# A change to a kernel

A Trainium2 kernel in Tile for eight cores. Each change is traced through the code before it is run; then its result is given, and at the end why.

## The inputs

From the reference program:

~~~python
D_MODEL = 1024
BATCH = 1
SEQ = 256
DEPTH = 1
POOL_WIDTH = 512
POOL_WINDOWS = (2, 4, 8, 16)
POOL_GROUPS = len(POOL_WINDOWS)
POOL_GROUP_WIDTH = POOL_WIDTH // POOL_GROUPS
N_HEADS = 8
HEAD_DIM = 64
ATTN_WIDTH = N_HEADS * HEAD_DIM
N_IDX_HEADS = 4
IDX_DIM = 64
IDX_SCALE = (IDX_DIM ** -0.5) * (N_IDX_HEADS ** -0.5)
ATTN_SCALE = HEAD_DIM ** -0.5
TOPK_MAX = 256
Q_BLOCK = 128
REL_BUCKETS = 32
REL_MAX_DIST = 128
N_BRANCHES = 2
N_EXPERTS = 32
TOP_K_EXPERTS = 4
D_FF = D_MODEL
SWIGLU_LIMIT = 7.0
SWIGLU_ALPHA = 1.702
RMS_EPS = 1e-5
NEG_BIG = -1e30
SPLIT_SIZES = (POOL_WIDTH, ATTN_WIDTH, ATTN_WIDTH, ATTN_WIDTH,
               N_IDX_HEADS * IDX_DIM, IDX_DIM, N_IDX_HEADS, N_BRANCHES * D_MODEL)
D_IN = sum(SPLIT_SIZES)
kernel_name = "hybrid_pool_dsa_gated_moe_block"
_drawn_inputs = setup_float32
def setup_float32(seed: int = 0) -> dict:
    key = jax.random.key(0)
    ks = jax.random.split(key, 20)
    f32 = jnp.float32
    nrm = lambda k, shape, sc: jax.random.normal(k, shape, f32) * sc
    return {
        "x": nrm(ks[0], (BATCH, SEQ, D_MODEL), 1.0),
        "mix_norm": 1.0 + nrm(ks[1], (DEPTH, D_MODEL), 0.02),
        "w_in": nrm(ks[2], (DEPTH, D_MODEL, D_IN), D_MODEL ** -0.5),
        "pool_w": nrm(ks[3], (DEPTH, POOL_GROUPS, POOL_GROUP_WIDTH, POOL_GROUP_WIDTH), POOL_GROUP_WIDTH ** -0.5),
        "pool_scale": 1.0 + nrm(ks[4], (DEPTH, POOL_WIDTH), 0.1),
        "w_branch_pool": nrm(ks[5], (DEPTH, POOL_WIDTH, D_MODEL), POOL_WIDTH ** -0.5),
        "w_branch_attn": nrm(ks[6], (DEPTH, ATTN_WIDTH, D_MODEL), ATTN_WIDTH ** -0.5),
        "rel_bias": nrm(ks[7], (REL_BUCKETS, N_HEADS), 0.5),
        "w_out": nrm(ks[8], (DEPTH, D_MODEL, D_MODEL), D_MODEL ** -0.5),
        "ffn_norm": 1.0 + nrm(ks[9], (DEPTH, D_MODEL), 0.02),
        "w_router": nrm(ks[10], (DEPTH, D_MODEL, N_EXPERTS), D_MODEL ** -0.5),
        "b_router": nrm(ks[11], (DEPTH, N_EXPERTS), 0.01),
        "w1": nrm(ks[12], (DEPTH, N_EXPERTS, D_MODEL, 2 * D_FF), D_MODEL ** -0.5),
        "b1": nrm(ks[13], (DEPTH, N_EXPERTS, 2 * D_FF), 0.01),
        "w2": nrm(ks[14], (DEPTH, N_EXPERTS, D_FF, D_MODEL), D_FF ** -0.5),
        "b2": nrm(ks[15], (DEPTH, N_EXPERTS, D_MODEL), 0.01),
        "final_norm": 1.0 + nrm(ks[16], (D_MODEL,), 0.02),
    }
def setup_float32(seed=0):
    import zlib
    import numpy as np
    out = dict(_drawn_inputs(seed))
    spreads = {}
    factors = {'b1': 8.0, 'b2': 8.0, 'final_norm': 2.854}
    for name, (base, spread) in spreads.items():
        noise = np.random.default_rng([zlib.crc32(name.encode()), seed]).standard_normal(out[name].shape)
        drawn = base * np.exp(spread * noise) if base else spread * noise
        out[name] = __import__('jax').numpy.asarray(drawn.astype(out[name].dtype))
    for name, factor in factors.items():
        out[name] = (out[name] * factor).astype(out[name].dtype)
    return out
def setup_inputs():
    return {k: jnp.asarray(v).astype(jnp.bfloat16) for k, v in setup_float32(0).items()}
~~~

## The kernel

This version passes the check below.

~~~python
import math
from contextlib import ExitStack
import numpy as np
import concourse.bass as bass
from concourse import mybir
from concourse.kernels.custom_comms import mesh
BF = mybir.dt.bfloat16
F16 = mybir.dt.float16
F32 = mybir.dt.float32
ALU = mybir.AluOpType
ACTF = mybir.ActivationFunctionType
AX = mybir.AxisListType
ALL = ("core_a", "core_b", "hbm")
GROUPS = [list(range(8))]
NEG = -1e30
SENT = -3e38
CAP = 64
EPS = 1e-5
NBUF = 56
NBUF2 = 12
INFLIGHT = 4
def input_shard_spec():
    return {
        "pool_w": (None, ("core_a", "core_b"), None, "hbm"),
        "pool_scale": (None, ALL),
        "w_branch_pool": (None, None, ALL),
        "w_branch_attn": (None, None, ALL),
        "rel_bias": (None, ALL),
        "w_out": (None, ALL, None),
        "w1": (None, ALL, None, None),
        "b1": (None, ALL, None),
        "w2": (None, ALL, None, None),
        "b2": (None, ALL, None),
    }
def _bucket(n):
    n = np.maximum(n, 0)
    nf = np.maximum(n, 1).astype(np.float32)
    large = 16 + (np.log(nf / np.float32(16)) / np.float32(math.log(128 / 16)) * np.float32(16)).astype(np.int32)
    return np.where(n < 16, n, np.minimum(large, 31))
def _consts():
    import ml_dtypes
    bf = ml_dtypes.bfloat16
    dist = 255 - np.arange(512)
    onehot = np.zeros((32, 512), np.float32)
    onehot[_bucket(dist), np.arange(512)] = 1.0
    t = np.arange(256)
    pools = []
    for w in (2, 4, 8, 16):
        d = t[None, :] - t[:, None]
        pools.append(((d >= 0) & (d < w)) / np.minimum(t + 1, w)[None, :] - np.eye(256))
    own = np.zeros((8, 128, 2, 2, 16), np.float32)
    fold = np.zeros((8, 16, 2, 2, 16), np.float32)
    for p in range(16):
        for j in range(2):
            for c in range(8):
                own[c, 16 * c + p, j, j, p] = 1.0
            fold[:, p, j, j, p] = 1.0
    i = np.arange(128)
    same = ((i[:, None] // 64 == i[None, :] // 64) & (i[:, None] % 16 == i[None, :] % 16)).astype(np.float32)
    flat = ((i[:, None] // 64 == i[None, :] // 16 % 2) & (i[:, None] % 16 == i[None, :] % 16)).astype(np.float32)
    misc = np.concatenate([fold.reshape(128, 64), same, flat], axis=1)
    return (
        onehot.astype(bf),
        np.stack(pools).astype(np.float16),
        own.reshape(8, 128, 64).astype(bf),
        misc.astype(np.float16),
    )
def kernel(tc, ins, outs):
    nc = tc.nc
    out = outs[0]
    onehot_np, pools_np, own_np, misc_np = _consts()
    onehot_d = nc.inline_tensor(onehot_np, name="c_onehot")
    pools_d = nc.inline_tensor(pools_np, name="c_pools")
    own_d = nc.inline_tensor(own_np, name="c_own")
    misc_d = nc.inline_tensor(misc_np, name="c_misc")
    skew_d = nc.dram_tensor("skew_scratch", [1, 512], BF)
    w_in = ins["w_in"][0]
    w_in_k = w_in.rearrange("(k p) c -> p k c", p=128)
    pid = nc.sync.partition_id()
    pid_v = nc.vector.partition_id()
    pg = pid // 2
    streams = (f"s{i}" for i in range(16))
    es = ExitStack()
    sb = es.enter_context(tc.tile_pool(name="sb", bufs=1))
    wp = es.enter_context(tc.tile_pool(name="wp", bufs=NBUF))
    mm = ExitStack()
    ea = ExitStack()
    A = ea.enter_context(tc.tile_pool(name="A", bufs=1))
    ps = mm.enter_context(tc.tile_pool(name="ps", bufs=1, space=bass.MemoryType.PSUM))
    def psum(name, tag, shape, dt=F32):
        return ps.tile(shape, dt, name=name, tag=tag)
    ld = nc.sync.dma_start
    gg = A.tile([16, 128], BF, name="gg")
    nc.scalar.dma_start(gg[0:8, :], ins["mix_norm"][0].rearrange("(k p) -> k p", p=128))
    nc.scalar.dma_start(gg[8:16, :], ins["ffn_norm"][0].rearrange("(k p) -> k p", p=128))
    xt = A.tile([128, 2, 1024], BF, name="xt")
    for t in range(2):
        ld(xt[:, t, :], ins["x"][0, t * 128 : (t + 1) * 128, :])
    relb = A.tile([32, 1], BF, name="relb")
    ld(relb[:], ins["rel_bias"][:, :])
    widx = A.tile([128, 8, 324], BF, name="widx")
    ld(widx[:], w_in_k[:, :, 2048:2372])
    oneh = A.tile([32, 512], BF, name="oneh")
    ld(oneh[:], onehot_d[:, :])
    wqkv = A.tile([128, 8, 3, 64], BF, name="wqkv")
    for j in (0, 1):
        ld(wqkv[:, :, j, :], w_in_k[:, :, bass.ds(pid * 64 + (512 + 512 * j), 64)])
    own = A.tile([128, 64], BF, name="own")
    ld(own[:], own_d[bass.ds(pid, 1), :, :].rearrange("o p m -> p (o m)"))
    ld(wqkv[:, :, 2, :], w_in_k[:, :, bass.ds(pid * 64 + 1536, 64)])
    psc = A.tile([128, 1], BF, name="psc")
    ld(psc[0:64, :], ins["pool_scale"][0].rearrange("(p o) -> p o", o=1))
    wpool = A.tile([128, 8, 128], BF, name="wpool")
    ld(wpool[:], w_in_k[:, :, bass.ds(pg * 128, 128)])
    gq = sb.tile([4, 2, 256], BF, name="gq")
    ld(gq[:, 0, :], ins["ffn_norm"][0].rearrange("(q f) -> q f", q=4))
    ld(gq[:, 1, :], ins["final_norm"][:].rearrange("(q f) -> q f", q=4))
    wgate = A.tile([128, 8, 2, 128], BF, name="wgate")
    ld(wgate[:, :, 0, :], w_in_k[:, :, bass.ds(pid * 128 + 2372, 128)])
    apool = A.tile([128, 2, 256], F16, name="apool")
    ld(apool[:], pools_d[bass.ds(pg, 1), :, :].rearrange("o (s p) t -> p (o s) t", p=128))
    poolw = A.tile([128, 64], BF, name="poolw")
    ld(poolw[:], ins["pool_w"][0, 0])
    ld(wgate[:, :, 1, :], w_in_k[:, :, bass.ds(pid * 128 + 3396, 128)])
    br = sb.tile([1, 32], BF, name="br")
    ld(br[:], ins["b_router"][0:1, :])
    wbr = sb.tile([128, 2, 4, 128], BF, name="wbr")
    ld(wbr[:, 1], ins["w_branch_pool"][0].rearrange("(q b) d -> q b d", b=4))
    ld(wbr[:, 0], ins["w_branch_attn"][0].rearrange("(q b) d -> q b d", b=4))
    misc = sb.tile([128, 320], F16, name="misc")
    ld(misc[:], misc_d[:, :])
    wout = sb.tile([128, 1024], BF, name="wout")
    ld(wout[:], ins["w_out"][0])
    wr = sb.tile([128, 8, 32], BF, name="wr")
    ld(wr[:], ins["w_router"][0].rearrange("(k p) e -> p k e", p=128))
    bb = sb.tile([128, 2048], BF, name="bb")
    b1s, b2s = bb[0:4, :], bb[32:36, 0:1024]
    ld(b1s, ins["b1"][0])
    ld(b2s, ins["b2"][0])
    last = []
    def load_piece(n, src):
        second = NBUF <= len(last) < NBUF + NBUF2
        t = (wp2[0] if second else wp).tile([128, 1024], BF, name="wch", tag="wch2" if second else "wch")
        view = t[:] if n is None else t[:].rearrange("p (j d) -> p j d", j=n)
        i_ = nc.sync.dma_start(view, src)
        if len(last) >= INFLIGHT:
            tc.add_manual_dep(
                i_.ins,
                last[-INFLIGHT].ins.name,
                mybir.DependencyInfo(mybir.DependencyClass.Sync, mybir.DependencyReason.DATA),
                reason="pace",
            )
        last.append(i_)
        return view
    wp2 = []
    w1c, w2c = [], []
    def load_expert(e):
        w1c.append(
            [[load_piece(None, ins["w1"][0, e, 128 * k : 128 * k + 128, 1024 * i : 1024 * i + 1024]) for k in range(8)] for i in range(2)]
        )
        w2v = ins["w2"][0, e].rearrange("(h f p) d -> h p f d", h=2, p=128)
        w2c.append(
            [[[load_piece(4, w2v[h][:, :, 512 * c + 256 * qq : 512 * c + 256 * qq + 256]) for c in range(2)] for h in range(2)] for qq in range(2)]
        )
    mhalf = sb.tile([128, 2], F32, name="mhalf")
    nc.gpsimd.memset(mhalf[:], -0.5)
    identf = sb.tile([128, 128], F32, name="identf")
    nc.gpsimd.memset(identf[:], 1.0)
    nc.gpsimd.affine_select(identf[:], identf[:], [[-1, 128]], ALU.is_equal, 0.0, base=0, channel_multiplier=1)
    identb = A.tile([128, 128], BF, name="identb")
    identh = sb.tile([128, 128], F16, name="identh")
    nc.vector.tensor_copy(identb[:], identf[:])
    nc.vector.tensor_copy(identh[:], identf[:])
    cneg = A.tile([128, 2, 256], F32, name="cneg")
    nc.gpsimd.memset(cneg[:], 0.0)
    for t in range(2):
        nc.gpsimd.affine_select(cneg[:, t, :], cneg[:, t, :], [[-1, 256]], ALU.is_ge, NEG, base=128 * t, channel_multiplier=1)
    onesh = sb.tile([128, 128], F16, name="onesh")
    nc.gpsimd.memset(onesh[:], 1.0)
    utri = sb.tile([128, 128], F16, name="utri")
    nc.gpsimd.affine_select(utri[:], onesh[:], [[1, 128]], ALU.is_gt, 0.0, base=0, channel_multiplier=-1)
    iota = sb.tile([128, CAP], F32, name="iota")
    nc.gpsimd.iota(iota[:], [[1, CAP]], base=0, channel_multiplier=0, allow_small_or_imprecise_dtypes=True)
    sel = sb.tile([4, 4, 64], BF, name="sel")
    nc.gpsimd.memset(sel[:], 1.0)
    nc.gpsimd.affine_select(sel[:], sel[:], [[-1, 4], [0, 64]], ALU.is_equal, 0.0, base=0, channel_multiplier=1)
    eq = sb.tile([4, 2, 4, 16], BF, name="eq")
    nc.gpsimd.memset(eq[:], 1.0)
    nc.gpsimd.affine_select(eq[:], eq[:], [[0, 2], [-1, 4], [0, 16]], ALU.is_equal, 0.0, base=0, channel_multiplier=1)
    ones1 = sb.tile([1, 32], F32, name="ones1")
    nc.gpsimd.memset(ones1[:], 1.0)
    warm = A.tile([1, 1], F32, name="warm")
    nc.scalar.activation(warm[:], mhalf[0:1, 0:1], ACTF.Exp)
    def rsqrt(dst, src):
        n, w = src.shape
        nc.gpsimd.tensor_scalar(dst[:], src[:], EPS, None, ALU.add)
        nc.gpsimd.tensor_tensor(dst[:], dst[:], mhalf[0:n, 0:w], ALU.pow)
    PE = mybir.EngineType.PE
    order = ExitStack()
    order.enter_context(tc.manual_schedule(engines={PE}))
    dummy = A.tile([128, 256], BF, name="dummy")
    nc.vector.memset(dummy[:], 0.0)
    spin = psum("spin", "bk6", [128, 256])
    def keep_busy(n, dst):
        for _ in range(n):
            nc.tensor.matmul(dst, dummy[:, 0:128], dummy[:], start=True, stop=True, skip_group_check=True)
    keep_busy(8, spin[:])
    gT_ps = psum("gT_ps", "bk2", [128, 16], BF)
    nc.tensor.transpose(gT_ps[:], gg[:], identb[0:16, 0:16])
    gT = sb.tile([128, 16], F32, name="gT")
    nc.vector.tensor_copy(gT[:], gT_ps[:])
    xhi = A.tile([128, 8, 256], F16, name="xhi")
    xlo = A.tile([128, 8, 256], F16, name="xlo")
    ss = A.tile([128, 2], F32, name="ss")
    rstd = sb.tile([128, 2], F32, name="rstd")
    xgs = []
    for t in range(2):
        pT = psum(f"pT{t}", f"bk{t}", [128, 8, 128], BF)
        for k in range(8):
            nc.tensor.transpose(pT[:, k, :], xt[:, t, 128 * k : 128 * k + 128], identb[:])
        for h in range(2):
            sl = slice(4 * h, 4 * h + 4)
            xg = A.tile([128, 4, 128], F32, name=f"xg{t}{h}")
            nc.vector.tensor_tensor(xg[:], pT[:, sl], gT[:, 4 * h : 4 * h + 4].unsqueeze(2).to_broadcast([128, 4, 128]), ALU.mult)
            nc.scalar.copy(xhi[:, sl, 128 * t : 128 * t + 128], xg[:])
            xgs.append((t, h, sl, xg))
    for t, h, sl, xg in xgs:
        hi = xhi[:, sl, 128 * t : 128 * t + 128]
        (nc.gpsimd if h else nc.vector).tensor_tensor(xlo[:, sl, 128 * t : 128 * t + 128], xg[:], hi, ALU.subtract)
    for t in range(2):
        junk = A.tile([128, 1024], BF, name=f"junk{t}", tag="junk")
        nc.scalar.activation(junk[:], xt[:, t, :], ACTF.Square, scale=1.0 / 32, accum_out=ss[:, t : t + 1])
    rsqrt(rstd, ss)
    def proj(pst, w, src=None, first=True, last=True):
        src = xhi if src is None else src
        for k in range(8):
            for o, w_ in zip(pst, w):
                nc.tensor.matmul(o, w_(k), src[:, k, :], start=(first and k == 0), stop=(last and k == 7), skip_group_check=True)
    qi = A.tile([128, 2, 256], F32, name="qi")
    ki = A.tile([128, 256], F32, name="ki")
    pk = psum("pk", "bk3", [128, 256])
    pq = [psum(f"pq{h}", f"bk{4 + h}", [128, 256]) for h in range(2)]
    idx = [([pk[0:64, :], pk[64:128, :]], [lambda k: widx[:, k, 256:320]] * 2)]
    for h in range(2):
        idx.append(([pq[h][:]], [lambda k, h=h: widx[:, k, 128 * h : 128 * h + 128]]))
    for pst, w in idx:
        proj(pst, w, xhi, True, False)
    rr_ps = psum("rr_ps", "bk7", [128, 512])
    nc.tensor.matmul(rr_ps[0:1, :], relb[:], oneh[:], start=True, stop=True)
    for pst, w in idx:
        proj(pst, w, xlo, False, True)
    rbc_ps = psum("rbc_ps", "bk2", [128, 256])
    for t in range(2):
        nc.tensor.matmul(rbc_ps[:, 128 * t : 128 * t + 128], rstd[:, t : t + 1].to_broadcast([128, 128]), identf[:], start=True, stop=True)
    rbc = A.tile([128, 256], F32, name="rbc")
    nc.scalar.copy(rbc[:], rbc_ps[:])
    nc.vector.tensor_tensor(ki[:], pk[:], rbc[:], ALU.mult)
    for h in range(2):
        nc.scalar.copy(qi[:, h, :], pq[h][:])
    wi = A.tile([128, 2, 4], F32, name="wi")
    pw = psum("pwi", "bk6", [128, 2, 4])
    for t in range(2):
        for i, src in enumerate((xhi, xlo)):
            for k in range(8):
                nc.tensor.matmul(pw[:, t, :], src[:, k, 128 * t : 128 * t + 128], widx[:, k, 320:324], start=(i + k == 0), stop=(i == 1 and k == 7))
    nc.vector.tensor_copy(wi[:], pw[:])
    score = []
    for t in (1, 0):
        S = 128 * (t + 1)
        banks = [psum(f"sc{t}_{j}", f"bk{(0 if t else 2) + j}", [128, 2, 256]) for j in range(2)]
        for h in range(4):
            j, i = h % 2, h // 2
            nc.tensor.matmul(
                banks[j][:, i, 0:S],
                qi[64 * j : 64 * j + 64, i, 128 * t : 128 * t + 128],
                ki[64 * j : 64 * j + 64, 0:S],
                start=True,
                stop=True,
                skip_group_check=True,
            )
        acc = cneg[:, t, 0:S]
        for h in range(4):
            j, i = h % 2, h // 2
            r = A.tile([128, 256], F32, name=f"relu{t}{h}", tag=f"relu{h}")
            nc.scalar.activation(r[:, 0:S], banks[j][:, i, 0:S], ACTF.Relu)
            a = A.tile([128, 256], F32, name=f"acc{t}{h}", tag=f"acc{t}{h % 2}")
            nc.vector.scalar_tensor_tensor(a[:, 0:S], r[:, 0:S], wi[:, t, h : h + 1], acc, ALU.mult, ALU.add)
            acc = a[:, 0:S]
        score.append((t, S, acc))
    order.close()
    rr = A.tile([1, 512], BF, name="rr")
    nc.scalar.copy(rr[:], rr_ps[0:1, :])
    nc.gpsimd.dma_start(skew_d[:], rr[:])
    hank = A.tile([128, 2, 256], BF, name="hank")
    for t in range(2):
        whole = skew_d[:]
        nc.gpsimd.dma_start(hank[:, t, :], bass.AP(tensor=whole.tensor, offset=whole.offset + 128 - 128 * t, ap=[[1, 128], [1, 256]]))
    flip = A.tile([128, 128], BF, name="flip")
    nc.gpsimd.memset(flip[:], 1.0)
    nc.gpsimd.affine_select(flip[:], flip[:], [[1, 128]], ALU.is_equal, 0.0, base=-127, channel_multiplier=1)
    qT = A.tile([64, 256], F16, name="qT")
    kT = A.tile([64, 256], F16, name="kT")
    pqk = psum("pqk", "bk4", [128, 256])
    pk2 = psum("pk2", "bk5", [128, 256])
    proj([pqk[0:64, :]], [lambda k: wqkv[:, k, 0, :]])
    proj([pk2[0:64, :]], [lambda k: wqkv[:, k, 1, :]])
    nc.vector.scalar_tensor_tensor(qT[:], pqk[0:64, :], 0.125, rbc[0:64, :], ALU.mult, ALU.mult)
    nc.vector.tensor_tensor(kT[:], pk2[0:64, :], rbc[0:64, :], ALU.mult)
    v = A.tile([128, 2, 64], F16, name="v")
    u = A.tile([128, 2, 128], F16, name="u")
    for t in range(2):
        pt = psum(f"ptok{t}", f"bk{6 + t}", [128, 192])
        for k in range(8):
            nc.tensor.matmul(pt[:, 0:64], xhi[:, k, 128 * t : 128 * t + 128], wqkv[:, k, 2, :], start=(k == 0), stop=(k == 7), skip_group_check=True)
            nc.tensor.matmul(pt[:, 64:192], xhi[:, k, 128 * t : 128 * t + 128], wpool[:, k, :], start=False, stop=(k == 7), skip_group_check=True)
        nc.scalar.mul(v[:, t, :], pt[:, 0:64], rstd[:, t : t + 1])
        nc.scalar.mul(u[:, t, :], pt[:, 64:192], rstd[:, t : t + 1])
    sg = sb.tile([128, 2, 256], F32, name="sg")
    for b in range(2):
        p = psum(f"pg{b}", f"bk{6 + b}", [128, 256])
        proj([p[:]], [lambda k, b=b: wgate[:, k, b, :]])
        zg = A.tile([128, 256], F32, name=f"zg{b}")
        nc.vector.tensor_tensor(zg[:], p[:], rbc[:], ALU.mult)
        nc.scalar.activation(sg[:, b, :], zg[:], ACTF.Tanh, scale=0.5)
        nc.gpsimd.tensor_scalar(sg[:, b, :], sg[:, b, :], 0.5, 0.5, ALU.mult, ALU.add)
    mine_p = sb.tile([64, 256], F16, name="mine_p")
    mine_a = sb.tile([64, 256], F16, name="mine_a")
    pp = psum("pp", "bk5", [128, 256])
    nc.tensor.matmul(pp[:], u[:, 0, :], apool[:, 0, :], start=True, stop=False)
    nc.tensor.matmul(pp[:], u[:, 1, :], apool[:, 1, :], start=False, stop=True)
    pooled = A.tile([128, 256], F16, name="pooled")
    nc.scalar.copy(pooled[:], pp[:])
    pm = psum("pm", "bk6", [128, 256])
    nc.tensor.matmul(pm[0:64, :], poolw[:], pooled[:], start=True, stop=True)
    pscf = A.tile([128, 1], F32, name="pscf")
    nc.gpsimd.tensor_copy(pscf[0:64, :], psc[0:64, :])
    nc.scalar.mul(mine_p[:], pm[0:64, :], pscf[0:64, 0:1])
    every = sb.tile([128, 2, 4, 256], F16, name="every")
    def exchange_channels(i, mine):
        mesh.tile_mesh_allgather_device(
            tc, every[:, i], mine[:], "R (a b) f -> S (R a) b f", sizes={"a": 16, "b": 4}, replica_groups=GROUPS, stream=next(streams)
        )
    exchange_channels(1, mine_p)
    fold = misc[:, 0:64].rearrange("p (j m) -> p j m", j=2)
    ownv = own[:].rearrange("p (j m) -> p j m", j=2)
    def fold_rows(pz, land, extra, paired=False):
        for j in range(2):
            for t in range(2):
                for q2 in range(2):
                    m = 2 * t + q2
                    q = 2 * q2 + j
                    if land is None:
                        l, rows = ownv[:, j, :], extra[:, t, 256 * q : 256 * q + 256]
                    elif paired:
                        l, rows = fold[:, j, :], land[:, j, t, q2, :]
                    else:
                        l, rows = fold[:, j, :], land[:, t, 256 * q : 256 * q + 256]
                    nc.tensor.matmul(
                        pz[32 * m : 32 * m + 32, :], l, rows, start=(land is None and j == 0), stop=(j == 1), skip_group_check=True, tile_position=(0, 32 * m)
                    )
    po_ = psum("pown", "bk5", [128, 256])
    fold_rows(po_, None, xt)
    xown = sb.tile([128, 256], F32, name="xown")
    nc.scalar.copy(xown[:], po_[:])
    lgb = []
    for t, S, _ in score:
        pl = psum(f"pl{t}", f"bk{7 if t else 4}", [128, 256])
        nc.tensor.matmul(pl[:, 0:S], qT[:, 128 * t : 128 * t + 128], kT[:, 0:S], start=True, stop=False)
        nc.tensor.matmul(pl[:, 0:S], flip[:], hank[:, t, 0:S], start=False, stop=True)
        l = A.tile([128, 256], F32, name=f"lgb{t}")
        nc.vector.tensor_tensor(l[:, 0:S], pl[:, 0:S], cneg[:, t, 0:S], ALU.add)
        lgb.append(l)
    for (t, S, work), l in zip(score, lgb):
        m8 = A.tile([128, 8], F32, name=f"m8_{t}")
        for r in range(8):
            nc.vector.max(m8[:], work)
            nc.vector.match_replace(work, m8[:], work, SENT)
        l2 = A.tile([128, 256], F32, name=f"l2_{t}", tag=f"relu{2 * t}")
        nc.vector.tensor_scalar(l2[:, 0:S], work, SENT, NEG, ALU.not_equal, ALU.mult)
        m = A.tile([128, 1], F32, name=f"m_{t}")
        l3 = A.tile([128, 256], F32, name=f"l3_{t}", tag=f"relu{2 * t + 1}")
        nc.vector.tensor_tensor_reduce(l3[:, 0:S], l2[:, 0:S], l[:, 0:S], 1.0, SENT, ALU.add, ALU.max, m[:])
        nc.vector.tensor_scalar(m[:], m[:], -1.0, None, ALU.mult)
        p = A.tile([128, 256], F16, name=f"p_{t}")
        den = A.tile([128, 1], F32, name=f"den_{t}")
        nc.scalar.activation(p[:, 0:S], l3[:, 0:S], ACTF.Exp, bias=m[:], accum_out=den[:])
        nc.vector.reciprocal(den[:], den[:])
        nc.vector.tensor_scalar(p[:, 0:S], p[:, 0:S], den[:], None, ALU.mult)
        pTp = psum(f"pTp{t}", f"bk{0 + t}", [128, 2, 128], F16)
        pTs = A.tile([128, 2, 128], F16, name=f"pTs{t}")
        for c in range(t + 1):
            nc.tensor.transpose(pTp[:, c, :], p[:, 128 * c : 128 * c + 128], identh[:])
        nc.scalar.copy(pTs[:, 0 : t + 1, :], pTp[:, 0 : t + 1, :])
        po = psum(f"po{t}", f"bk{2 + t}", [128, 128])
        for c in range(t + 1):
            nc.tensor.matmul(po[0:64, :], v[:, c, :], pTs[:, c, :], start=(c == 0), stop=(c == t))
        nc.scalar.copy(mine_a[:, 128 * t : 128 * t + 128], po[0:64, :])
    exchange_channels(0, mine_a)
    ea.close()
    B = es.enter_context(tc.tile_pool(name="B", bufs=1, reuse_waits="tile"))
    wp2.append(es.enter_context(tc.tile_pool(name="wp2", bufs=NBUF2, reuse_waits="tile")))
    same = B.tile([128, 2, 128], F32, name="same")
    nc.gpsimd.tensor_copy(same[:].rearrange("p a m -> p (a m)"), misc[:, 64:320])
    gq_ps = psum("gq_ps", "bk6", [128, 2, 256])
    nc.tensor.matmul(gq_ps[:].rearrange("p a f -> p (a f)"), eq[:].rearrange("q t r p -> q (t r p)"), gq[:].rearrange("q a f -> q (a f)"), start=True, stop=True)
    gl = B.tile([128, 2, 256], F32, name="gl")
    nc.scalar.copy(gl[:], gq_ps[:])
    wrf = B.tile([128, 8, 32], F32, name="wrf")
    nc.gpsimd.tensor_copy(wrf[:], wr[:])
    brf = B.tile([1, 32], F32, name="brf")
    nc.gpsimd.tensor_copy(brf[:], br[:])
    brb_ps = psum("brb_ps", "bk7", [128, 32])
    nc.tensor.matmul(brb_ps[0:32, :], ones1[:], brf[:], start=True, stop=True)
    brb = B.tile([32, 32], F32, name="brb")
    nc.scalar.copy(brb[:], brb_ps[0:32, :])
    yp = psum("yp", "bk5", [128, 256])
    ya = psum("ya", "bk6", [128, 256])
    for i, y_ in ((1, yp), (0, ya)):
        for b in range(4):
            nc.tensor.matmul(y_[:], wbr[:, i, b, :], every[:, i, b, :], start=(b == 0), stop=(b == 3))
    m0 = B.tile([128, 256], F32, name="m0")
    m1 = B.tile([128, 256], F32, name="m1")
    mg = B.tile([128, 256], F16, name="mg")
    nc.vector.tensor_tensor(m0[:], yp[:], sg[:, 0, :], ALU.mult)
    part = B.tile([128, 2, 1024], F16, name="part", tag="part")
    for t in range(2):
        sl = slice(128 * t, 128 * t + 128)
        nc.vector.tensor_tensor(m1[:, sl], ya[:, sl], sg[:, 1, sl], ALU.mult)
        nc.vector.tensor_tensor(mg[:, sl], m0[:, sl], m1[:, sl], ALU.add)
        for d in range(2):
            po = psum(f"pw{t}{d}", f"bk{2 * t + d}", [128, 512])
            nc.tensor.matmul(po[:], mg[:, sl], wout[:, 512 * d : 512 * d + 512], start=True, stop=True)
            (nc.vector.tensor_copy if d else nc.scalar.copy)(part[:, t, 512 * d : 512 * d + 512], po[:])
    land = B.tile([128, 2, 1024], F16, name="land", tag="land")
    mesh.tile_mesh_alltoall_device(tc, land[:], part[:], "R (S p) t f -> S (R p) t f", sizes={"p": 16}, replica_groups=GROUPS, stream=next(streams))
    px = psum("px", "bk4", [128, 256])
    nc.tensor.matmul(px[:], identf[:], xown[:], start=True, stop=False, skip_group_check=True)
    fold_rows(px, land, None)
    x1 = B.tile([128, 256], F32, name="x1")
    nc.vector.tensor_copy(x1[:], px[:])
    jk = B.tile([128, 256], F32, name="jk")
    st = B.tile([128, 2], F32, name="st")
    nc.scalar.activation(jk[:], px[:], ACTF.Square, scale=1.0 / 32, accum_out=st[:, 0:1])
    def row_rstd(pst, st, name, n=2):
        for a in range(n):
            nc.tensor.matmul(pst[:, a : a + 1], same[:, a, :], st[:, 0:1], start=True, stop=True)
        r = B.tile([128, 2], F32, name=name)
        nc.vector.tensor_scalar(r[:, 0:n], pst[:, 0:n], EPS, None, ALU.add)
        nc.gpsimd.tensor_tensor(r[:, 0:n], r[:, 0:n], mhalf[:, 0:n], ALU.pow)
        return r
    r1 = row_rstd(psum("s1", "bk5", [128, 2]), st, "r1")
    hT_ps = psum("hT_ps", "bk6", [128, 2, 128])
    hT = B.tile([128, 4, 2, 2, 16], F32, name="hT")
    for c in range(2):
        nc.tensor.transpose(hT_ps[:, c, :], x1[:, 128 * c : 128 * c + 128], identf[:])
        nc.vector.tensor_tensor(
            hT[:, :, c].rearrange("p q t r -> p t q r"),
            hT_ps[:, c, :].rearrange("p (t q r) -> p t q r", t=2, q=4),
            gT[:, 8:16].rearrange("p (q c) -> p c q", c=2)[:, c].unsqueeze(1).unsqueeze(3).to_broadcast([128, 2, 4, 16]),
            ALU.mult,
        )
    rl = psum("rl", "bk7", [128, 32])
    for k in range(8):
        nc.tensor.matmul(rl[0:32, :], hT[:, k // 2, k % 2].rearrange("p t r -> p (t r)"), wrf[:, k, :], start=(k == 0), stop=(k == 7))
    h2 = B.tile([128, 256], F16, name="h2")
    nc.vector.scalar_tensor_tensor(h2[:], x1[:], r1[:, 0:1], gl[:, 0, :], ALU.mult, ALU.mult)
    hall = B.tile([128, 2, 1024], F16, name="hall", tag="hall")
    mesh.tile_mesh_allgather_device(
        tc, hall[:], h2[:], "R (t q p) f -> S (R p) t (q f)", sizes={"t": 2, "q": 4, "p": 16}, replica_groups=GROUPS, stream=next(streams)
    )
    lg = B.tile([32, 40], F32, name="lg")
    nc.gpsimd.memset(lg[:, 32:40], -2e38)
    nc.vector.scalar_tensor_tensor(lg[:, 0:32], rl[0:32, :], r1[0:32, 1:2], brb[:], ALU.mult, ALU.add)
    t8 = B.tile([32, 8], F32, name="t8")
    nc.vector.max(t8[:], lg[:, 0:32])
    ng = B.tile([32, 1], F32, name="ng")
    nc.vector.tensor_scalar(ng[:], t8[:, 0:1], -1.0, None, ALU.mult)
    ex = B.tile([32, 32], F32, name="ex")
    nc.scalar.activation(ex[:], lg[:, 0:32], ACTF.Exp, bias=ng[:])
    lg2 = B.tile([32, 40], F32, name="lg2")
    nc.vector.memset(t8[:, 4:8], -2e38)
    nc.vector.match_replace(lg2[:], t8[:], lg[:], SENT)
    es_ = B.tile([32, 1], F32, name="es")
    nc.vector.scalar_tensor_tensor(ex[:], lg2[:, 0:32], SENT, ex[:], ALU.is_equal, ALU.mult, accum_out=es_[:])
    nc.vector.reciprocal(es_[:], es_[:])
    cmb = B.tile([32, 32], F16, name="cmb")
    nc.vector.tensor_scalar(cmb[:], ex[:], es_[:], None, ALU.mult)
    call = B.tile([128, 2, 32], F16, name="call")
    mesh.tile_mesh_allgather_device(tc, call[:], cmb[:], "R (t p) e -> S (R p) t e", sizes={"t": 2}, replica_groups=GROUPS, stream=next(streams))
    spin2 = psum("spin2", "bk4", [128, 256])
    for _ in range(26):
        nc.tensor.matmul(spin2[:], h2[:, 0:128], h2[:], start=True, stop=True, skip_group_check=True)
    for e in range(4):
        load_expert(e)
    mm.close()
    pe = es.enter_context(tc.tile_pool(name="pe", bufs=1, space=bass.MemoryType.PSUM))
    comb = B.tile([128, 2, 4], F32, name="comb")
    nc.vector.tensor_copy(comb[:], call[:, :, bass.ds(pid_v * 4, 4)])
    half = B.tile([128, 2, 4], F32, name="half")
    nc.gpsimd.tensor_scalar(half[:], comb[:], 0.5, None, ALU.mult)
    mask = B.tile([128, 2, 4], F16, name="mask")
    nc.vector.tensor_scalar(mask[:], comb[:], 0.0, None, ALU.is_gt)
    ppos = pe.tile([128, 2, 4], F32, name="ppos", tag="pa0")
    nc.tensor.matmul(ppos[:, 0, :], utri[:], mask[:, 0, :], start=True, stop=True)
    nc.tensor.matmul(ppos[:, 1, :], onesh[:], mask[:, 0, :], start=True, stop=False)
    nc.tensor.matmul(ppos[:, 1, :], utri[:], mask[:, 1, :], start=False, stop=True)
    pos = B.tile([128, 2, 4], F32, name="pos")
    nc.vector.scalar_tensor_tensor(pos[:], ppos[:], 1.0, mask[:], ALU.add, ALU.mult)
    nc.vector.tensor_scalar(pos[:], pos[:], -1.0, None, ALU.add)
    P = B.tile([128, 2, 4, CAP], F16, name="P")
    PG = B.tile([128, 2, 4, 2, CAP], F16, name="PG")
    for t in range(2):
        nc.vector.tensor_tensor(
            P[:, t],
            iota[:].unsqueeze(1).to_broadcast([128, 4, CAP]),
            pos[:, t, :].unsqueeze(2).to_broadcast([128, 4, CAP]),
            ALU.is_equal,
        )
        for c in range(2):
            nc.gpsimd.tensor_tensor(PG[:, t, :, c, :], P[:, t], half[:, t, :].unsqueeze(2).to_broadcast([128, 4, CAP]), ALU.mult)
    hsel = B.tile([128, 8, 256], F16, name="hsel")
    dtags = ("y0", "y1", "pa1", "pa0")
    for d2 in range(4):
        ph = pe.tile([128, 2, 256], F32, name=f"ph{d2}", tag=dtags[d2])
        for i in range(2):
            d = 2 * d2 + i
            for t in range(2):
                nc.tensor.matmul(
                    ph[:, i, :], hall[:, t, 128 * d : 128 * d + 128], P[:, t].rearrange("p e s -> p (e s)"), start=(t == 0), stop=(t == 1)
                )
        (nc.scalar.copy if d2 % 2 else nc.vector.tensor_copy)(hsel[:, 2 * d2 : 2 * d2 + 2, :], ph[:])
    mo = B.tile([128, 2, 2, 2, 256], F16, name="mo", tag="part")
    land2 = B.tile([128, 2, 2, 2, 256], F16, name="land2", tag="land")
    pa, gs, acts = {}, {}, {}
    def flat(x):
        return x[:].rearrange("p f s -> p (f s)")
    def up_or_gate(e, i):
        p_ = pe.tile([128, 8, 64], F32, name=f"pa{e}{i}", tag=f"pa{i}")
        for f in range(8):
            ff = 8 * i + f
            nc.tensor.matmul(p_[:, f, :], b1s[:, 128 * ff : 128 * ff + 128], sel[:, e, :], start=(f == 0), stop=False, skip_group_check=True)
        for k in range(8):
            for f in range(8):
                nc.tensor.matmul(
                    p_[:, f, :], w1c[e][i][k][:, 128 * f : 128 * f + 128], hsel[:, k, 64 * e : 64 * e + 64], start=False, stop=(k == 7), skip_group_check=True
                )
        if i == 0:
            g_ = B.tile([128, 512], F32, name=f"g_{e}", tag="g_")
            th = B.tile([128, 512], F32, name=f"th{e}", tag="th")
            gs[e] = B.tile([128, 512], F32, name=f"gs{e}", tag="gs", bufs=2)
            nc.vector.tensor_scalar(g_[:], flat(p_), 7.0, None, ALU.min)
            nc.scalar.activation(th[:], g_[:], ACTF.Tanh, scale=0.851)
            nc.vector.scalar_tensor_tensor(gs[e][:], th[:], 1.0, g_[:], ALU.add, ALU.mult)
        else:
            u_ = B.tile([128, 512], F32, name=f"u_{e}", tag="u_")
            acts[e] = B.tile([128, 8, 64], BF, name=f"act{e}", tag="act", bufs=2)
            nc.vector.tensor_scalar(u_[:], flat(p_), 7.0, -7.0, ALU.min, ALU.max)
            nc.vector.scalar_tensor_tensor(flat(acts[e]), u_[:], 1.0, gs[e][:], ALU.add, ALU.mult)
    def down(e):
        for qq in range(2):
            py = pe.tile([128, 256], F32, name=f"py{e}{qq}", tag=f"y{qq}")
            for f in range(8):
                for c in range(2):
                    nc.tensor.matmul(
                        py[64 * c : 64 * c + 64, :], acts[e][:, f, :], w2c[e][qq][f // 4][c][:, f % 4, :], start=(f == 0), stop=(f == 7), skip_group_check=True
                    )
            y = B.tile([128, 256], F16, name=f"y{e}{qq}", tag="ysb", bufs=2)
            nc.scalar.copy(y[:], py[:])
            for t in range(2):
                for c in range(2):
                    dst = acc[t][c][:, 256 * qq : 256 * qq + 256]
                    nc.tensor.matmul(
                        dst, G[64 * c : 64 * c + 64, e, 128 * t : 128 * t + 128], y[64 * c : 64 * c + 64, :], start=False, stop=(e == 3), skip_group_check=True
                    )
                    if e == 3:
                        (nc.vector.tensor_copy if c else nc.scalar.copy)(mo[:, qq, t, c, :], dst)
            if e == 3:
                mesh.tile_mesh_alltoall_device(
                    tc,
                    land2[:, qq].rearrange("p t c f -> p t (c f)"),
                    mo[:, qq].rearrange("p t c f -> p t (c f)"),
                    "R (S p) t f -> S (R p) t f",
                    sizes={"p": 16},
                    replica_groups=GROUPS,
                    stream=next(streams),
                )
    up_or_gate(0, 0)
    G = B.tile([128, 4, 256], F16, name="G")
    cTt = B.tile([128, 256], F16, name="cT")
    cT = cTt[32:36, :]
    for t in range(2):
        pgt = pe.tile([128, 4, 128], F16, name=f"pgt{t}", tag=f"y{t}")
        for e in range(4):
            nc.tensor.transpose(pgt[:, e, :], PG[:, t, e].rearrange("p c s -> p (c s)"), identh[:])
        nc.vector.tensor_copy(G[:, :, 128 * t : 128 * t + 128], pgt[:])
    combh = B.tile([128, 2, 4], F16, name="combh")
    nc.gpsimd.tensor_copy(combh[:], comb[:])
    pctt = pe.tile([128, 256], F16, name="pct", tag="y1")
    pct = pctt[32:36, :]
    for t in range(2):
        nc.tensor.transpose(pct[:, 128 * t : 128 * t + 128], combh[:, t, :], identh[:])
    nc.scalar.copy(cT, pct)
    acc = [[pe.tile([128, 512], F32, name=f"acc{t}{c}", tag=f"o{2 * t + c}") for c in range(2)] for t in range(2)]
    for t in range(2):
        for c in range(2):
            nc.tensor.matmul(acc[t][c][:], cT[:, 128 * t : 128 * t + 128], b2s[:, 512 * c : 512 * c + 512], start=True, stop=False, skip_group_check=True)
    up_or_gate(0, 1)
    for e in range(4):
        if e < 3:
            up_or_gate(e + 1, 0)
        down(e)
        if e < 3:
            up_or_gate(e + 1, 1)
    pz = pe.tile([128, 256], F32, name="pz", tag="pa0")
    nc.tensor.matmul(pz[:], identf[:], x1[:], start=True, stop=False, skip_group_check=True)
    fold_rows(pz, land2, None, paired=True)
    st2 = B.tile([128, 2], F32, name="st2")
    nc.scalar.activation(jk[:], pz[:], ACTF.Square, scale=1.0 / 32, accum_out=st2[:, 0:1])
    r2 = row_rstd(pe.tile([128, 2], F32, name="s2", tag="pa1"), st2, "r2", 1)
    fo = B.tile([128, 256], BF, name="fo")
    nc.vector.scalar_tensor_tensor(fo[:], pz[:], r2[:, 0:1], gl[:, 1, :], ALU.mult, ALU.mult)
    fall = B.tile([128, 2, 1024], BF, name="fall", tag="hall")
    for t in range(2):
        mesh.tile_mesh_allgather_device(
            tc, fall[:, t], fo[64 * t : 64 * t + 64, :], "R (q p) f -> S (R p) (q f)", sizes={"q": 4, "p": 16}, replica_groups=GROUPS, stream=next(streams)
        )
        nc.sync.dma_start(out[0, 128 * t : 128 * t + 128, :], fall[:, t])
    es.close()
~~~

## The check

Each version is built for the chip and then run in the instruction-level simulator with its race detector on. The run must end, and the outputs must be finite and agree with the reference within bounds. A version can fail by a data race, a semaphore race, a deadlock, NaN or inf, wrong values, a read of memory that it has not written, or a refusal by the build. The simulator fills memory that was never written with NaN and refuses most reads of bytes that still belong to an earlier tile. Tile gives a tile its slot at its first write; tiles of one tag take their slots in the order in which the code first writes them, while other ready work may be reordered; a deadlock over slots is found when the kernel is built.

## Change 1, to the kernel above

~~~diff
--- before.py
+++ after.py
@@ -17,7 +17,7 @@
 CAP = 64
 EPS = 1e-5
 NBUF = 56
-NBUF2 = 12
+NBUF2 = 8
 INFLIGHT = 4
 def input_shard_spec():
     return {
@@ -154,10 +154,13 @@
         return view
     wp2 = []
     w1c, w2c = [], []
-    def load_expert(e):
-        w1c.append(
-            [[load_piece(None, ins["w1"][0, e, 128 * k : 128 * k + 128, 1024 * i : 1024 * i + 1024]) for k in range(8)] for i in range(2)]
-        )
+    def load_expert(e, up_only=None):
+        if up_only is not False:
+            w1c.append(
+                [[load_piece(None, ins["w1"][0, e, 128 * k : 128 * k + 128, 1024 * i : 1024 * i + 1024]) for k in range(8)] for i in range(2)]
+            )
+        if up_only:
+            return
         w2v = ins["w2"][0, e].rearrange("(h f p) d -> h p f d", h=2, p=128)
         w2c.append(
             [[[load_piece(4, w2v[h][:, :, 512 * c + 256 * qq : 512 * c + 256 * qq + 256]) for c in range(2)] for h in range(2)] for qq in range(2)]
@@ -181,9 +184,6 @@
     nc.gpsimd.affine_select(utri[:], onesh[:], [[1, 128]], ALU.is_gt, 0.0, base=0, channel_multiplier=-1)
     iota = sb.tile([128, CAP], F32, name="iota")
     nc.gpsimd.iota(iota[:], [[1, CAP]], base=0, channel_multiplier=0, allow_small_or_imprecise_dtypes=True)
-    sel = sb.tile([4, 4, 64], BF, name="sel")
-    nc.gpsimd.memset(sel[:], 1.0)
-    nc.gpsimd.affine_select(sel[:], sel[:], [[-1, 4], [0, 64]], ALU.is_equal, 0.0, base=0, channel_multiplier=1)
     eq = sb.tile([4, 2, 4, 16], BF, name="eq")
     nc.gpsimd.memset(eq[:], 1.0)
     nc.gpsimd.affine_select(eq[:], eq[:], [[0, 2], [-1, 4], [0, 16]], ALU.is_equal, 0.0, base=0, channel_multiplier=1)
@@ -204,7 +204,7 @@
     def keep_busy(n, dst):
         for _ in range(n):
             nc.tensor.matmul(dst, dummy[:, 0:128], dummy[:], start=True, stop=True, skip_group_check=True)
-    keep_busy(8, spin[:])
+    keep_busy(14, spin[:])
     gT_ps = psum("gT_ps", "bk2", [128, 16], BF)
     nc.tensor.transpose(gT_ps[:], gg[:], identb[0:16, 0:16])
     gT = sb.tile([128, 16], F32, name="gT")
@@ -224,6 +224,7 @@
             nc.vector.tensor_tensor(xg[:], pT[:, sl], gT[:, 4 * h : 4 * h + 4].unsqueeze(2).to_broadcast([128, 4, 128]), ALU.mult)
             nc.scalar.copy(xhi[:, sl, 128 * t : 128 * t + 128], xg[:])
             xgs.append((t, h, sl, xg))
+    keep_busy(14, spin[:])
     for t, h, sl, xg in xgs:
         hi = xhi[:, sl, 128 * t : 128 * t + 128]
         (nc.gpsimd if h else nc.vector).tensor_tensor(xlo[:, sl, 128 * t : 128 * t + 128], xg[:], hi, ALU.subtract)
@@ -323,6 +324,11 @@
         nc.vector.tensor_tensor(zg[:], p[:], rbc[:], ALU.mult)
         nc.scalar.activation(sg[:, b, :], zg[:], ACTF.Tanh, scale=0.5)
         nc.gpsimd.tensor_scalar(sg[:, b, :], sg[:, b, :], 0.5, 0.5, ALU.mult, ALU.add)
+    b1_ps = psum("b1_ps", "bk4", [128, 16, 4], BF)
+    for ff in range(16):
+        nc.tensor.transpose(b1_ps[:, ff, :], b1s[:, 128 * ff : 128 * ff + 128], identb[0:4, 0:4])
+    b1T = sb.tile([128, 16, 4], F32, name="b1T")
+    nc.scalar.copy(b1T[:], b1_ps[:])
     mine_p = sb.tile([64, 256], F16, name="mine_p")
     mine_a = sb.tile([64, 256], F16, name="mine_a")
     pp = psum("pp", "bk5", [128, 256])
@@ -395,6 +401,9 @@
         for c in range(t + 1):
             nc.tensor.matmul(po[0:64, :], v[:, c, :], pTs[:, c, :], start=(c == 0), stop=(c == t))
         nc.scalar.copy(mine_a[:, 128 * t : 128 * t + 128], po[0:64, :])
+    spin1 = psum("spin1", "bk7", [128, 256])
+    for _ in range(18):
+        nc.tensor.matmul(spin1[:], p[:, 0:128], hank[:, 0, :], start=True, stop=True, skip_group_check=True)
     exchange_channels(0, mine_a)
     ea.close()
     B = es.enter_context(tc.tile_pool(name="B", bufs=1, reuse_waits="tile"))
@@ -490,8 +499,10 @@
     spin2 = psum("spin2", "bk4", [128, 256])
     for _ in range(26):
         nc.tensor.matmul(spin2[:], h2[:, 0:128], h2[:], start=True, stop=True, skip_group_check=True)
-    for e in range(4):
-        load_expert(e)
+    load_expert(0)
+    load_expert(1)
+    load_expert(2)
+    load_expert(3)
     mm.close()
     pe = es.enter_context(tc.tile_pool(name="pe", bufs=1, space=bass.MemoryType.PSUM))
     comb = B.tile([128, 2, 4], F32, name="comb")
@@ -500,13 +511,17 @@
     nc.gpsimd.tensor_scalar(half[:], comb[:], 0.5, None, ALU.mult)
     mask = B.tile([128, 2, 4], F16, name="mask")
     nc.vector.tensor_scalar(mask[:], comb[:], 0.0, None, ALU.is_gt)
-    ppos = pe.tile([128, 2, 4], F32, name="ppos", tag="pa0")
+    ppos = pe.tile([128, 3, 4], F32, name="ppos", tag="pa0")
     nc.tensor.matmul(ppos[:, 0, :], utri[:], mask[:, 0, :], start=True, stop=True)
     nc.tensor.matmul(ppos[:, 1, :], onesh[:], mask[:, 0, :], start=True, stop=False)
     nc.tensor.matmul(ppos[:, 1, :], utri[:], mask[:, 1, :], start=False, stop=True)
+    for t in range(2):
+        nc.tensor.matmul(ppos[:, 2, :], onesh[:], mask[:, t, :], start=(t == 0), stop=(t == 1))
     pos = B.tile([128, 2, 4], F32, name="pos")
-    nc.vector.scalar_tensor_tensor(pos[:], ppos[:], 1.0, mask[:], ALU.add, ALU.mult)
+    nc.vector.scalar_tensor_tensor(pos[:], ppos[:, 0:2, :], 1.0, mask[:], ALU.add, ALU.mult)
     nc.vector.tensor_scalar(pos[:], pos[:], -1.0, None, ALU.add)
+    cnt = B.tile([1, 4], F32, name="cnt")
+    nc.scalar.copy(cnt[:], ppos[0:1, 2, :])
     P = B.tile([128, 2, 4, CAP], F16, name="P")
     PG = B.tile([128, 2, 4, 2, CAP], F16, name="PG")
     for t in range(2):
@@ -529,33 +544,102 @@
                     ph[:, i, :], hall[:, t, 128 * d : 128 * d + 128], P[:, t].rearrange("p e s -> p (e s)"), start=(t == 0), stop=(t == 1)
                 )
         (nc.scalar.copy if d2 % 2 else nc.vector.tensor_copy)(hsel[:, 2 * d2 : 2 * d2 + 2, :], ph[:])
-    mo = B.tile([128, 2, 2, 2, 256], F16, name="mo", tag="part")
-    land2 = B.tile([128, 2, 2, 2, 256], F16, name="land2", tag="land")
-    pa, gs, acts = {}, {}, {}
+    gs, acts = {}, {}
     def flat(x):
         return x[:].rearrange("p f s -> p (f s)")
     def up_or_gate(e, i):
         p_ = pe.tile([128, 8, 64], F32, name=f"pa{e}{i}", tag=f"pa{i}")
-        for f in range(8):
-            ff = 8 * i + f
-            nc.tensor.matmul(p_[:, f, :], b1s[:, 128 * ff : 128 * ff + 128], sel[:, e, :], start=(f == 0), stop=False, skip_group_check=True)
         for k in range(8):
             for f in range(8):
                 nc.tensor.matmul(
-                    p_[:, f, :], w1c[e][i][k][:, 128 * f : 128 * f + 128], hsel[:, k, 64 * e : 64 * e + 64], start=False, stop=(k == 7), skip_group_check=True
+                    p_[:, f, :], w1c[e][i][k][:, 128 * f : 128 * f + 128], hsel[:, k, 64 * e : 64 * e + 64], start=(k == 0 and f == 0), stop=(k == 7), skip_group_check=True
                 )
+        x = B.tile([128, 512], F32, name=f"x{e}{i}", tag=f"up{i}")
+        nc.vector.tensor_tensor(x[:].rearrange("p (f s) -> p f s", f=8), p_[:], bias1(e, i), ALU.add)
         if i == 0:
-            g_ = B.tile([128, 512], F32, name=f"g_{e}", tag="g_")
-            th = B.tile([128, 512], F32, name=f"th{e}", tag="th")
             gs[e] = B.tile([128, 512], F32, name=f"gs{e}", tag="gs", bufs=2)
-            nc.vector.tensor_scalar(g_[:], flat(p_), 7.0, None, ALU.min)
-            nc.scalar.activation(th[:], g_[:], ACTF.Tanh, scale=0.851)
-            nc.vector.scalar_tensor_tensor(gs[e][:], th[:], 1.0, g_[:], ALU.add, ALU.mult)
+            gate(gs[e][:], x[:])
         else:
-            u_ = B.tile([128, 512], F32, name=f"u_{e}", tag="u_")
             acts[e] = B.tile([128, 8, 64], BF, name=f"act{e}", tag="act", bufs=2)
-            nc.vector.tensor_scalar(u_[:], flat(p_), 7.0, -7.0, ALU.min, ALU.max)
-            nc.vector.scalar_tensor_tensor(flat(acts[e]), u_[:], 1.0, gs[e][:], ALU.add, ALU.mult)
+            up(flat(acts[e]), x[:], gs[e][:])
+    def gate(dst, x):
+        th = B.tile([128, 512], F32, name="th", tag="th")
+        n = x.shape[0]
+        nc.vector.tensor_scalar(x, x, 7.0, None, ALU.min)
+        nc.scalar.activation(th[0:n, :], x, ACTF.Tanh, scale=0.851)
+        nc.vector.scalar_tensor_tensor(dst, th[0:n, :], 1.0, x, ALU.add, ALU.mult)
+    def up(dst, x, g):
+        nc.vector.tensor_scalar(x, x, 7.0, -7.0, ALU.min, ALU.max)
+        nc.vector.scalar_tensor_tensor(dst, x, 1.0, g, ALU.add, ALU.mult)
+    def bias1(e, i):
+        return b1T[:, 8 * i : 8 * i + 8, e].unsqueeze(2).to_broadcast([128, 8, 64])
+    def extra_pass(e, posx):
+        Px = B.tile([128, 2, 64], F16, name="Px")
+        PGx = B.tile([128, 2, 64], F16, name="PGx")
+        for t in range(2):
+            nc.vector.tensor_scalar(Px[:, t, :], iota[:], posx[:, t, bass.ds(e, 1)], None, ALU.is_equal)
+            nc.vector.tensor_scalar(PGx[:, t, :], Px[:, t, :], half[:, t, bass.ds(e, 1)], None, ALU.mult)
+        hx = pe.tile([128, 8, 64], F32, name="hx", tag="y0")
+        for d in range(8):
+            for t in range(2):
+                nc.tensor.matmul(hx[:, d, :], hall[:, t, 128 * d : 128 * d + 128], Px[:, t, :], start=(t == 0), stop=(t == 1))
+        hs = B.tile([128, 8, 64], F16, name="hs", tag="hs")
+        nc.vector.tensor_copy(hs[:], hx[:])
+        gx = pe.tile([64, 256], F16, name="gx", tag="y1")
+        for t in range(2):
+            nc.tensor.transpose(gx[:, 128 * t : 128 * t + 128], PGx[:, t], identh[:])
+        Gx = B.tile([64, 256], F16, name="Gx")
+        nc.vector.tensor_copy(Gx[:], gx[:])
+        def piece(src, name):
+            x = B.tile([128, 1024], BF, name=name, tag="wx", bufs=2)
+            nc.gpsimd.dma_start(x[:], src)
+            return x
+        b1x = B.tile([64, 2048], BF, name="b1x", tag="part")
+        nc.gpsimd.dma_start(b1x[:], ins["b1"][0, bass.ds(e, 1), :].to_broadcast([64, 2048]))
+        gsx = B.tile([64, 1024], F32, name="gsx", tag="land")
+        ax = B.tile([64, 1024], F16, name="ax", tag="ax")
+        for i in range(2):
+            px_ = [pe.tile([64, 512], F32, name=f"px{i}{j}", tag=f"pa{j}" if i == 0 else f"y{j}") for j in range(2)]
+            for k in range(8):
+                w = piece(ins["w1"][0, bass.ds(e, 1), 128 * k : 128 * k + 128, 1024 * i : 1024 * i + 1024].rearrange("a p f -> (a p) f"), f"wx{i}{k}")
+                for j in range(2):
+                    nc.tensor.matmul(px_[j][:], hs[:, k, :], w[:, 512 * j : 512 * j + 512], start=(k == 0), stop=(k == 7))
+            for j in range(2):
+                sl = slice(512 * j, 512 * j + 512)
+                x = B.tile([128, 512], F32, name=f"xx{i}{j}", tag=f"up{i}")
+                nc.vector.tensor_tensor(x[0:64, :], px_[j][:], b1x[:, 1024 * i + 512 * j : 1024 * i + 512 * j + 512], ALU.add)
+                if i == 0:
+                    gate(gsx[:, sl], x[0:64, :])
+                else:
+                    up(ax[:, sl], x[0:64, :], gsx[:, sl])
+        at = pe.tile([128, 8, 64], F16, name="at", tag="pa0")
+        for f in range(8):
+            nc.tensor.transpose(at[:, f, :], ax[:, 128 * f : 128 * f + 128], identh[0:64, 0:64])
+        aT = B.tile([128, 8, 64], F16, name="aT", tag="hs")
+        nc.vector.tensor_copy(aT[:], at[:])
+        yx = [pe.tile([64, 512], F32, name=f"yx{c}", tag=("pa1", "y0")[c]) for c in range(2)]
+        for f in range(8):
+            w = piece(ins["w2"][0, bass.ds(e, 1), 128 * f : 128 * f + 128, :].rearrange("a p f -> (a p) f"), f"wy{f}")
+            for c in range(2):
+                nc.tensor.matmul(yx[c][:], aT[:, f, :], w[:, 512 * c : 512 * c + 512], start=(f == 0), stop=(f == 7))
+        ys = B.tile([64, 2, 512], F16, name="ys", tag="ax")
+        for c in range(2):
+            nc.scalar.copy(ys[:, c, :], yx[c][:])
+            for t in range(2):
+                nc.tensor.matmul(acc[t][c][:], Gx[:, 128 * t : 128 * t + 128], ys[:, c, :], start=False, stop=False, skip_group_check=True)
+    def combine(qq, py, g, sfx, done=None):
+        y = B.tile([128, 256], F16, name=f"y{qq}{sfx}", tag="ysb", bufs=2)
+        nc.scalar.copy(y[:], py[:])
+        for t in range(2):
+            for c in range(2):
+                dst = acc[t][c][:, 256 * qq : 256 * qq + 256]
+                nc.tensor.matmul(
+                    dst, g[64 * c : 64 * c + 64, 128 * t : 128 * t + 128], y[64 * c : 64 * c + 64, :], start=False, stop=done is not None, skip_group_check=True
+                )
+                if done is not None:
+                    done(qq, t, c, dst)
+    def emit(qq, t, c, src):
+        (nc.vector.tensor_copy if c else nc.scalar.copy)(mo[:, qq, t, c, :], src)
     def down(e):
         for qq in range(2):
             py = pe.tile([128, 256], F32, name=f"py{e}{qq}", tag=f"y{qq}")
@@ -564,16 +648,7 @@
                     nc.tensor.matmul(
                         py[64 * c : 64 * c + 64, :], acts[e][:, f, :], w2c[e][qq][f // 4][c][:, f % 4, :], start=(f == 0), stop=(f == 7), skip_group_check=True
                     )
-            y = B.tile([128, 256], F16, name=f"y{e}{qq}", tag="ysb", bufs=2)
-            nc.scalar.copy(y[:], py[:])
-            for t in range(2):
-                for c in range(2):
-                    dst = acc[t][c][:, 256 * qq : 256 * qq + 256]
-                    nc.tensor.matmul(
-                        dst, G[64 * c : 64 * c + 64, e, 128 * t : 128 * t + 128], y[64 * c : 64 * c + 64, :], start=False, stop=(e == 3), skip_group_check=True
-                    )
-                    if e == 3:
-                        (nc.vector.tensor_copy if c else nc.scalar.copy)(mo[:, qq, t, c, :], dst)
+            combine(qq, py, G[:, e, :], str(e), emit if e == 3 else None)
             if e == 3:
                 mesh.tile_mesh_alltoall_device(
                     tc,
@@ -593,6 +668,15 @@
         for e in range(4):
             nc.tensor.transpose(pgt[:, e, :], PG[:, t, e].rearrange("p c s -> p (c s)"), identh[:])
         nc.vector.tensor_copy(G[:, :, 128 * t : 128 * t + 128], pgt[:])
+    more = B.tile([1, 4], F32, name="more")
+    most = B.tile([1, 1], F32, name="most")
+    nc.vector.reduce_max(most[:], cnt[:], axis=mybir.AxisListType.X)
+    for i in range(3):
+        nc.gpsimd.tensor_scalar(more[:, i : i + 1], most[:], float(CAP * (i + 1)), None, ALU.is_gt)
+    nc.gpsimd.tensor_tensor(more[:, 0:1], more[:, 0:1], more[:, 1:2], ALU.add)
+    nc.gpsimd.tensor_tensor(more[:, 0:1], more[:, 0:1], more[:, 2:3], ALU.add)
+    morei = B.tile([1, 1], mybir.dt.int32, name="morei")
+    nc.gpsimd.tensor_copy(morei[:], more[:, 0:1])
     combh = B.tile([128, 2, 4], F16, name="combh")
     nc.gpsimd.tensor_copy(combh[:], comb[:])
     pctt = pe.tile([128, 256], F16, name="pct", tag="y1")
@@ -605,12 +689,21 @@
         for c in range(2):
             nc.tensor.matmul(acc[t][c][:], cT[:, 128 * t : 128 * t + 128], b2s[:, 512 * c : 512 * c + 512], start=True, stop=False, skip_group_check=True)
     up_or_gate(0, 1)
-    for e in range(4):
-        if e < 3:
-            up_or_gate(e + 1, 0)
+    for e in range(3):
+        up_or_gate(e + 1, 0)
         down(e)
-        if e < 3:
-            up_or_gate(e + 1, 1)
+        up_or_gate(e + 1, 1)
+    passes = nc.values_load_multi_w_load_instructions(morei[0:1, 0:1], min_val=0, max_val=3, skip_runtime_bounds_check_because="a sum of three comparisons")[1][0]
+    with tc.If(passes > 0):
+        posx = B.tile([128, 2, 4], F32, name="posx")
+        nc.vector.tensor_copy(posx[:], pos[:])
+        with tc.For_i(0, passes):
+            nc.vector.tensor_scalar(posx[:], posx[:], -float(CAP), None, ALU.add)
+            with tc.For_i(0, 4) as e_:
+                extra_pass(e_, posx)
+    mo = B.tile([128, 2, 2, 2, 256], F16, name="mo", tag="part")
+    land2 = B.tile([128, 2, 2, 2, 256], F16, name="land2", tag="land")
+    down(3)
     pz = pe.tile([128, 256], F32, name="pz", tag="pa0")
     nc.tensor.matmul(pz[:], identf[:], x1[:], start=True, stop=False, skip_group_check=True)
     fold_rows(pz, land2, None, paired=True)
~~~

### Trace

1. The diff in order.
 - `NBUF2` 12 to 8: tag `wch2` loses four slots.
 - `load_expert` gains `up_only`; later four plain calls.
 - `sel` is removed.
 - `keep_busy(14, ...)` twice into `spin` (bk6).
 - `b1_ps` (bk4) and `b1T` are new.
 - `spin1` (bk7) is new, reading `p` and `hank`.
 - `ppos` grows to three columns; `cnt` is new.
 - `up_or_gate` adds its bias on VectorE through `x`, tags `up0`, `up1`.
 - `gate`, `up`, `bias1`, `extra_pass`, `combine`, `emit` are new.
 - `more`, `most`, `morei` feed `passes`; an `If` holds two loops; `mo`, `land2` and `down(3)` move behind it.

2. Weight slots. One expert is 16 + 8 = 24 pieces, 96 in all. Pieces 0..55 take `wp`, 56..63 take `wp2`, 64..95 take `wp` slots 0..31 again. Does a load wait on a reader that itself waits for that load?
 - Pieces 64..71 are expert 2's w2 and need expert 0's i=0 pieces 0..7, read by `up_or_gate(0, 0)`.
 - Pieces 72..79 (expert 3, i=0) need 8..15, read by `up_or_gate(0, 1)`.
 - Pieces 80..87 (expert 3, i=1) need slots among those of 16..31, read by `up_or_gate(1, 0)` and `down(0)`.
 - Pieces 88..95 (expert 3, w2) need the rest of 16..31, read by the same two.
 All these readers stand before the `If`, and none uses a piece from 64 up. The pace edges point to earlier pieces only. No cycle.

3. Space. B gains `Px` 256, `PGx` 256, `hs` 1024, `Gx` 512, `wx` 2 x 2048 = 4096, `ax` 2048, `posx` 32, and four small tiles of 32 after padding: 8352 bytes per partition. `up0`, `up1` replace `g_`, `u_` at 2048 each. `wp2` gives back 4 x 2048 = 8192. In `sb`, `sel` gives back 512 and `b1T` takes 16*4*4 = 256. Net 8352 + 256 - 512 - 8192 = -96. `b1x` is 2048*2 = 4096, the size of `part`; `gsx` is 1024*4 = 4096, the size of `land`. The peak does not rise.

4. `b1_ps`. Sixteen transposes of `b1s[:, 128 * ff : ...]`, [4,128], with `identb[0:4, 0:4]`, fill [128,4] BF each. The PSUM page of the Trainium skill says a 2-byte transpose writes pairs as one word; each output is four elements at an 8-byte offset, so every pair is aligned. `b1T[p, ff, e]` is b1[e, 128*ff + p], and `bias1(e, i)` takes ff = 8i..8i+7, matching column f of `p_`. `b1s` was loaded by DMA and `identb` is still in A. bk4 order stays `pq0`, `pqk`, `b1_ps`, `pl0`. Every element that `scalar.copy` reads is written.

5. `up_or_gate` start flags. Only k=0, f=0 carries `start`. `p_` is 8*64*4 = 2048 bytes, one whole bank. The PSUM page states that `first_mm` clears the bank's bits and that a later matmul overwrites where the bit is clear. So f=1..7 at k=0 overwrite, and k=1..7 add. At (k=7, f=7) the bank is complete. The bias add has one PSUM input, `p_[:]`, and one SBUF input, which VectorE allows. `gate` and `up` repeat the old clamp, tanh and products on `x` in SBUF.

6. `spin1`. After the loop `p` is the t=0 tile, of which only 0:128 is written; the matmul reads `p[:, 0:128]`. `hank[:, 0, :]` is written for all 256 columns (highest source index 128+127+255 = 510 of 512). Both tiles are in A, closed later. bk7 held `pl1`, read into `lgb`; `brb_ps` follows. Nobody reads `spin1`, so its values do not matter. The second `keep_busy` writes `spin` before `pwi` takes bk6 and reads `dummy`, which was memset.

7. `ppos` and `cnt`. Three groups run one after another in one bank: column 1 ends before column 2 starts, so a `start` that clears bits meets only finished sums. `ppos[:, 2, :]` is the total per expert. VectorE reads 0:2 and ScalarE reads `ppos[0:1, 2, :]`; Tile orders two engines on one bank. `more[:, 3]` stays unwritten and is never read. The three comparisons with 64, 128, 192 sum to 0..3, and 4*64 = 256 covers all tokens. `morei` is an int32 copy in SBUF, written before the register load.

8. `extra_pass` banks. Do its tiles collide? y0: `hx`, `px10`, `yx1`. y1: `gx`, `px11`. pa0: `px00`, `at`. pa1: `px01`, `yx0`. Each successor is first written after the predecessor's reader in code: `hx` to `hs`, `gx` to `Gx`, `px0j` to `x`, `px10` to `x`. With o0..o3 for `acc` that is eight banks. SBUF tags: `aT` follows the last read of `hs`, `ys` follows the transposes of `ax`, `wx` has two slots and its pieces are read in load order. No slot is awaited by its own holder.

9. `extra_pass` operands. `Px[:, t, :]` is [128,64], so `hx[:, d, :]` is [128,64]; `PGx[:, t]` transposes to [64,128]; `at[:, f, :]` is [128,64] with `identh[0:64, 0:64]`. `px_` and `yx` are 512 fp32, one bank. GpSimd touches SBUF and DMA only. `b1x` comes from a step-0 source, and a DMA source may repeat. The w1 view merges a dimension of one with the rows. `posx[:, t, bass.ds(e, 1)]` is a register-held [128,1] fp32 scalar; how the builder takes that form is not printed, and `comb` already reads a register-held column on VectorE. The contributions add into `acc` with `start=False`, after the `cT` matmuls set it.

10. Would the extra passes change a result? If no expert exceeds 64 tokens, `passes` is 0 and the body is skipped. If one does, `posx` drops by 64 per pass and the next slots match `iota`, with `half` undoing the factor 2 of `gs`. Either path is arithmetically right.

11. `mo`, `land2`, closures. `emit` and `down` look both names up when `down(3)` runs, after their creation. Tag `part` goes `part`, `b1x`, `mo`; `land` goes `land`, `gsx`, `land2`. `land` was last read by `fold_rows(px, land, None)`. Could a peer write `land2` while the slot is busy? The helper's handshake is not printed, but the passing code already put `land2` into a used slot through it. `acc` is read out by `emit` only after `down(3)`'s `stop` matmuls, and `down(3)`'s weights were loaded before the `If`. The repeated name `th` is like the repeated `wch`.

12. Forecast. No printed line yields a fault. The riskiest new accesses are the register-addressed scalars and the control flow around `passes`, whose builder internals are unseen; the value is closed by `morei` being written ahead of the load and by tags whose first writes stand in order. A pass is the likelier outcome, with a builder refusal as the remaining chance.

Verdict before the run: it passes the check (chance of passing: 74 in 100).

### Result

The version passed the check.

## Why change 1 passed

A near version deadlocked:

~~~text
concourse.bass_interp.DeadlockException: Deadlock detected!
Tile fall_2128 (needed by I-2131, InstRemoteDMABroadcastHostgenTriggerAnt from custom_comms/mesh.py::135) is waiting for a slot of tag 'hall' of pool 'B' (bufs=1); all of that tag's slots are held by hall_780.
Tile x01_1261 (needed by I-1262, InstTensorTensor from kernel.py::558) is waiting for a slot of tag 'x1' of pool 'B' (bufs=1); all of that tag's slots are held by x1_752.
Tile pa11_1384 (needed by I-1385, InstMatmult from kernel.py::554) is waiting for a slot of tag 'pa1' of pool 'pe' (bufs=1); all of that tag's slots are held by pa01_1196.
[cut]
~~~

From that version to this one:

~~~diff
--- before.py
+++ after.py
@@ -555,5 +555,5 @@
                     p_[:, f, :], w1c[e][i][k][:, 128 * f : 128 * f + 128], hsel[:, k, 64 * e : 64 * e + 64], start=(k == 0 and f == 0), stop=(k == 7), skip_group_check=True
                 )
-        x = B.tile([128, 512], F32, name=f"x{e}{i}", tag=f"x{i}")
+        x = B.tile([128, 512], F32, name=f"x{e}{i}", tag=f"up{i}")
         nc.vector.tensor_tensor(x[:].rearrange("p (f s) -> p f s", f=8), p_[:], bias1(e, i), ALU.add)
         if i == 0:
@@ -607,5 +607,5 @@
             for j in range(2):
                 sl = slice(512 * j, 512 * j + 512)
-                x = B.tile([128, 512], F32, name=f"xx{i}{j}", tag=f"x{i}")
+                x = B.tile([128, 512], F32, name=f"xx{i}{j}", tag=f"up{i}")
                 nc.vector.tensor_tensor(x[0:64, :], px_[j][:], b1x[:, 1024 * i + 512 * j : 1024 * i + 512 * j + 512], ALU.add)
                 if i == 0:
~~~

The place that could most easily break is the tag of the new bias tile in `up_or_gate`: `x = B.tile([128, 512], F32, name=f"x{e}{i}", tag=f"up{i}")`. Pool `B` has `bufs=1`, and a tile given no tag gets one from its own name. `x1 = B.tile([128, 256], F32, name="x1")` therefore owns tag `x1`. Its last reader is `nc.tensor.matmul(pz[:], identf[:], x1[:], ...)`, near the end of the kernel.

The near version wrote `tag=f"x{i}"`, which for i=1 is the same `x1`. The message names the pair: `x01_1261` waits for tag 'x1', held by `x1_752`. That holder is freed only after the `pz` matmul. That matmul is the first write of `pz`, whose tag `pa0` goes to `at` of `extra_pass` before it. `at` is transposed from `ax`, which is computed from `xx10` and `xx11`, and in the near version these take tag `x1` after `x01`. The cycle is closed and the build finds it.

The `pa1` line follows: `pa01_1196` cannot be released until the blocked add has read it. The `hall` line is likely a consequence too, since `extra_pass` still reads `hall`.

With `up0` and `up1` only the bias tiles `x` of `up_or_gate` and `extra_pass` share a tag, and each `x` is last read by `gate` or `up` before the next one. The deciding rule, one slot per tag at `bufs=1`, comes from the code and the message.

On a chip. No chip run of this version is shown, and a pass in the simulator leaves that open.

The trace in hindsight. The forecast was right. The risk that the near version exposes is covered only in part: step 3 counts `up0` and `up1` in bytes and step 8 checks slot order inside `extra_pass`, but no step compares the new tags with tags taken from names such as `x1`. Step 11 relied on the helper's unprinted handshake, and step 9 left the builder's handling of a register-held `[128,1]` scalar open. The pass shows that the build accepts that operand. It does not show that the extra passes ran or give right values there; which way `passes` went is not printed.

To carry over. When a change adds a tile with an explicit tag to a `bufs=1` pool, expand the tag's format string and compare it with every tag in that pool, those that come from a tile's own name included, then find the current holder's last reader.
